# A change to a kernel

A Trainium2 kernel in raw Bass. Each change is traced through the code before it is run; then its result is given, and at the end why.

## The inputs

From the reference program:

~~~python
D_MODEL = 1024
BATCH = 1
SEQ = 256
DEPTH = 2
D_FF = 2816
NORM_EPS = 1e-6
FFN_RES_WEIGHT = 0.5
GM_WIDTH = 512
GM_GROUPS = 4
GM_CHUNK = 128
RET_HEADS = 4
RET_DK = 64
RET_DV = 128
RET_CHUNK = 128
NSA_HEADS = 8
NSA_KV = 2
NSA_REP = NSA_HEADS // NSA_KV
NSA_DH = 64
CMP_LEN = 32
CMP_STRIDE = 16
CMP_HIDDEN = 128
SLC_BLOCK = 64
N_SELECT = 16
WINDOW = 512
Q_BLOCK = 128
N_NSA_BRANCH = 3
N_MIXERS = 3
MIX_WIDTH = 512
IN_SPLITS = (GM_WIDTH, GM_WIDTH, RET_HEADS * RET_DK, RET_HEADS * RET_DK, RET_HEADS * RET_DV, RET_HEADS * RET_DV, NSA_HEADS * NSA_DH, 6 * NSA_KV * NSA_DH, N_NSA_BRANCH * NSA_HEADS)
D_IN = sum(IN_SPLITS)
BIG = 1e9
NEG = -1e30
_first_inputs = first_inputs
_narrow_inputs = first_inputs
GRID_W = 64
HEAD_DIM = 64
BRANCH_WIDTH = 512
N_BRANCHES = 4
FOURIER_GROUPS = 8
FOURIER_GROUP_DIM = BRANCH_WIDTH // FOURIER_GROUPS
GQA_Q_HEADS = 8
GQA_KV_HEADS = 2
MLSTM_HEADS = 4
MLSTM_HEAD_DIM = BRANCH_WIDTH // MLSTM_HEADS
MLSTM_CHUNK = 128
CONV_W = 3
def setup_inputs(seed=0):
    out = dict(first_inputs(seed))
    for name, value in second_inputs(seed + 1).items():
        if name != "x":
            out[name + "_2"] = value
    return out
def setup_inputs(seed=0):
    import zlib
    import numpy as np
    out = dict(_drawn_inputs(seed))
    spreads = {}
    factors = {'norm_mix_g_2': 5.202,
     'qk_norm_g_2': 8.0,
     'mlstm_norm_g_2': 8.0,
     'diff_lambda_2': 3.142,
     'diff_norm_g_2': 8.0,
     'norm_ffn_g_2': 6.305,
     'conv_b_2': 8.0,
     'final_norm_g_2': 2.735}
    for name, (base, spread) in spreads.items():
        noise = np.random.default_rng([zlib.crc32(name.encode()), seed]).standard_normal(out[name].shape)
        drawn = base * np.exp(spread * noise) if base else spread * noise
        out[name] = __import__('jax').numpy.asarray(drawn.astype(out[name].dtype))
    for name, factor in factors.items():
        out[name] = (out[name] * factor).astype(out[name].dtype)
    return out
~~~

## The kernel

This version passes the check below. Parts that the changes do not touch are left out, as marked.

~~~python
import math
from contextlib import ExitStack, contextmanager
import numpy as np
import concourse.bass as bass
from concourse import mybir
F32 = mybir.dt.float32
F32R = mybir.dt.float32r
ALU = mybir.AluOpType
ACT = mybir.ActivationFunctionType
AX = mybir.AxisListType
P = 128
D = 1024
KC = D // P
SEQ = 256
NT = SEQ // P
# ... lines 16 to 25 left out
FFN_TILES = 3 * FFN_PAIRS
# ... lines 27 to 36 left out
STREAM1 = F2_AT + FFN_TILES
BLOCK2_AT = DEPTH * STREAM1
# ... lines 39 to 54 left out
class Phase:
    def __init__(self, nc, ctx, sem_ctx, prefix):
        self.nc, self.ctx, self.sem_ctx, self.prefix, self.all = nc, ctx, sem_ctx, prefix, []
    def sb(self, name, shape, dt=F32):
        return self.ctx.enter_context(self.nc.sbuf_tensor(self.prefix + name, shape, dt))
    def sem(self, name):
        self.all.append(self.sem_ctx.enter_context(self.nc.semaphore(self.prefix + name)))
        return self.all[-1]
    def sem2(self, name):
        return [self.sem(f"{name}{j}") for j in range(2)]
class Core:
    def __init__(self, nc, ctx):
        def sb(name, shape, dt=F32):
            return ctx.enter_context(nc.sbuf_tensor(name, shape, dt))
# ... lines 69 to 77 left out
        self.bank = [ctx.enter_context(nc.psum_tensor(f"bank{i}", [P, 512], F32)) for i in range(8)]
        sem = lambda name: ctx.enter_context(nc.semaphore(name))
# ... lines 80 to 86 left out
        self.ring = None
# ... lines 88 to 95 left out
    def phase(self, name, last_of_layer=False):
        self.phases += 1
        with ExitStack() as ctx:
            sem_ctx = ExitStack()
            ph = Phase(self.nc, ctx, sem_ctx, f"{name}{self.phases}_")
            if self.stale is not None:
                self.clear(self.stale.all)
            yield ph
            if self.stale is not None:
# ... lines 105 to 125 left out
        for ring in (self.raw, self.hi, self.lo, self.landed, self.hi_done, self.lo_done, self.used):
# ... lines 127 to 140 left out
class Ring:
    def __init__(self, k, stream, places, signals):
        self.k, self.stream = k, stream
        self.places = places + [stream.per_layer, stream.per_layer + 1]
        self.before = []
# ... lines 146 to 149 left out
        self.loaded = self.hi = self.lo = 2
    def loads_to(self, sp, n):
        for m in range(self.loaded, min(n, len(self.places))):
            self.k.load(sp, self.stream[self.places[m]], m % 2, m // 2)
            self.loaded = m + 1
# ... lines 155 to 158 left out
    def lo_to(self, eng, n):
        for m in range(self.lo, min(n, len(self.places))):
            self.k.split_lo(eng, m % 2, m // 2)
            self.lo = m + 1
# ... lines 163 to 169 left out
        self.eng, self.sem, self.n = eng, sem, 0
# ... lines 171 to 174 left out
class Stream:
    def __init__(self, tiles, l, start, per_layer):
        self.tiles, self.l, self.start, self.per_layer = tiles, l, start, per_layer
    def __getitem__(self, at):
        return self.tiles[bass.ds(self.l * self.per_layer + (at + self.start), 1), :, :].rearrange("a p n -> (a p) n")
class RootMeanSquare:
# ... lines 181 to 184 left out
    def scalar(self, act, made, values):
        for t in range(NT):
            act.wait_ge(made, values[t])
# ... lines 188 to 194 left out
def norm_phase(k, gain, first=None, loads=(), halve=None):
    nc = k.nc
    ring = k.ring
    with k.phase("norm") as ph:
        xn = ph.sb("xn", [P, NT, D])
        normed, turned, hi_done, lo_done, loaded = (
            ph.sem(n) for n in ("normed", "turned", "hi_done", "lo_done", "loaded"))
        halved, taken = ph.sem("halved"), ph.sem("taken")
        with nc.Block() as block:
            @block.sync
            def _(sp):
                for dst, src in loads:
                    sp.dma_start(dst, src).then_inc(loaded, 16)
                if first:
                    ring.loads_to(sp, 4)
                if loads:
                    sp.wait_ge(loaded, 16 * len(loads))
            @block.scalar
            def _(act):
# ... lines 214 to 220 left out
                if halve is not None:
# ... lines 222 to 258 left out
def ffn_phase(k, stream, base, n0, conv, res, last_of_layer=False):
    nc = k.nc
    N = FFN_PAIRS
    ab = k.bank[0:2]
    acc = k.bank[4:8]
    ring = k.ring
    nth, seen = n0 // 2, ring.before[n0:n0 + 2]
    end = n0 + 2 * N
    with k.phase("ffn", last_of_layer) as ph, k.third_slot(ph):
# ... lines 268 to 280 left out
        with nc.Block() as block:
            @block.sync
            def _(sp):
                def up(i):
                    for j in range(2):
                        k.load(sp, stream[2 * i + (base + j)], j, nth + i)
                def down(i):
                    k.load(sp, stream[i + (base + 2 * N)], 2, i + 1)
# ... lines 289 to 294 left out
                ring.loaded = end
                ring.loads_to(sp, end + (2 if last_of_layer else 4))
            @block.scalar
            def _(act):
                def post(i, j):
                    first = isinstance(i, int) and i == 0
                    act.wait_ge(up_done[j], seen[j] + i + 1)
                    if conv is None:
# ... lines 303 to 331 left out
                ring.hi = end
                ring.hi_to(act, end + 2)
                root.scalar(act, res_done, (2, 4))
            @block.vector
            def _(dve):
                def post(i, j):
                    first = isinstance(i, int) and i == 0
                    if conv is not None:
                        if not first:
                            dve.wait_ge(act_done[j], i)
                        dve.tensor_copy(tap[j][:], conv[:, bass.ds(2 * i + j, 1), :].rearrange("p a b -> p (a b)")
                                        ).then_inc(tap_done[j], 1)
                        dve.wait_ge(tap_done[j], i + 1)
                        dve.wait_ge(mid_done[j], i + 1)
                        dve.scalar_tensor_tensor(out=cv[j][:, 1:SEQ], in0=ab[j][:, 0:SEQ - 1], scalar=tap[j][:, 0:1],
                                                 in1=cv[j][:, 1:SEQ], op0=ALU.mult, op1=ALU.add).then_inc(conv1[j], 1)
                        dve.wait_ge(conv1[j], i + 1)
                        dve.scalar_tensor_tensor(out=cv[j][:, 0:SEQ - 1], in0=ab[j][:, 1:SEQ], scalar=tap[j][:, 2:3],
                                                 in1=cv[j][:, 0:SEQ - 1], op0=ALU.mult, op1=ALU.add
                                                 ).then_inc(conv2[j], 1)
                    dve.wait_ge(act_done[j], i + 1)
                    if not first:
                        dve.wait_ge(glo_done[j], i)
                    dve.tensor_tensor(g[j][:], s1[j][:], ab[j][:, SEQ:2 * SEQ], ALU.mult).then_inc(g_done[j], 1)
                ring.lo_to(dve, n0 + 2)
                post(0, 0)
                k.split_lo(dve, 0, nth + 1)
                post(0, 1)
                k.split_lo(dve, 1, nth + 1)
                with dve.Fori(1, N - 1) as i:
                    k.split_lo(dve, 2, i)
                    post(i, 0)
                    k.split_lo(dve, 0, nth + i + 1)
                    post(i, 1)
                    k.split_lo(dve, 1, nth + i + 1)
                k.split_lo(dve, 2, N - 1)
                post(N - 1, 0)
# ... lines 369 to 381 stand in the diff
                    pool.wait_ge(g_done[j], i + 1)
                    if not (isinstance(i, int) and i == 0):
                        pool.wait_ge(down_done, i)
                    pool.tensor_tensor(g_hi[j][:], g[j][:], zero[:], ALU.add).then_inc(ghi_done[j], 1)
                    pool.wait_ge(ghi_done[j], i + 1)
                    pool.tensor_tensor(g_lo[j][:], g[j][:], g_hi[j][:].bitcast(F32), ALU.subtract
                                       ).then_inc(glo_done[j], 1)
                pool.memset(zero[:], 0.0).then_inc(zeroed, 1)
                pool.wait_ge(zeroed, 1)
                halve(0, 0)
                halve(0, 1)
                with pool.Fori(1, N) as i:
                    halve(i, 0)
                    halve(i, 1)
                root.pool(pool)
            @block.tensor
            def _(pe):
                def up(i, j):
                    if not (isinstance(i, int) and nth + i == 0):
                        pe.wait_ge(k.lo_done[j], nth + i)
                    if not (isinstance(i, int) and i == 0):
                        pe.wait_ge(g_done[j], i)
                    features_major(pe, k, j, 0, ab[j][:, 0:SEQ])
                    last = features_major(pe, k, j, 1, ab[j][:, SEQ:2 * SEQ])
                    last.then_inc(up_done[j], 1)
                def down(i, start, stop):
                    pe.wait_ge(k.lo_done[2], i + 1)
                    for j in range(2):
                        pe.wait_ge(glo_done[j], i + 1)
                        for t in range(NT):
                            for n in range(2):
                                w = slice(j * D + n * 512, j * D + (n + 1) * 512)
                                ts = slice(t * P, (t + 1) * P)
                                last = three_passes(pe, acc[2 * t + n][:], (g_hi[j][:, ts], g_lo[j][:, ts]),
# ... lines 416 to 433 left out
def proj_phase(k, n0, roles, kept):
    nc = k.nc
    ring = k.ring
    n_tiles = len(roles)
    with k.phase("proj") as ph:
# ... lines 439 to 441 left out
        for _, func, _ in roles:
            count[func is not None] += 1
            out_of.append((act_out if func is not None else dve_out, count[func is not None]))
        with nc.Block() as block:
            @block.sync
            def _(sp):
                ring.loads_to(sp, n0 + n_tiles + 3)
                for sem, value in kept:
# ... lines 450 to 468 left out
            def _(act):
                for n, (_, func, out) in enumerate(roles):
                    ring.hi_to(act, n0 + min(n + 2, n_tiles + 1))
                    if func is not None:
# ... lines 473 to 476 left out
            def _(dve):
                for n, (_, func, out) in enumerate(roles):
                    ring.lo_to(dve, n0 + min(n + 2, n_tiles + 1))
                    if func is None:
                        ring.wait_used(dve, n0 + n, 1)
                        dve.tensor_copy(out, out_view(n)).then_inc(dve_out, 1)
                ring.lo_to(dve, n0 + n_tiles + 1)
class Turn:
    def __init__(self, k, ph, y, hi, lo, banks=(0, 1, 2, 3)):
# ... lines 486 to 503 left out
class Merge:
# ... lines 505 to 542 left out
    def spot(self, eng, name, i):
        upto = self.first + sum(self.plan[:i + (name == "pe")])
        self.begin_splits(eng, name)
# ... lines 546 to 549 left out
    def begin_splits(self, eng, name):
        n = self.units[self.first][0]
        if name == "act":
            self.k.ring.hi_to(eng, n + 2)
        elif name == "pool":
            self.k.ring.lo_to(eng, n + 2)
# ... lines 556 to 576 left out
    def gate_out(self, act, u):
        k = self.k
        n, half, b, c, is_gate = self.units[u]
        if is_gate:
# ... lines 581 to 585 left out
            bias = self.half_bias[:, b * KC + c:b * KC + c + 1] if self.half_bias is not None else 0.0
# ... lines 587 to 612 left out
    def split(self, pool, u):
        n, half = self.units[u][:2]
        if half == 1 and u < self.done - 1:
            self.k.ring.lo_to(pool, n + 3)
def gmlp_phase(k, mg, wT_dram, rows_dram, l, uT, v):
# ... lines 618 to 620 left out
    with k.phase("gmlp") as ph:
# ... lines 622 to 630 left out
        with nc.Block() as block:
            @block.sync
            def _(sp):
                sp.dma_start(wT[:], wT_dram[bass.ds(l, 1), :, :].rearrange("a p (g t) -> (a p) g t", g=G)
                             ).then_inc(w_in, 16)
                sp.dma_start(rows[:], rows_dram[bass.ds(l, 1), 0:3 * BW].partition_broadcast(P).rearrange(
# ... lines 637 to 639 left out
            def _(pool):
                mg.begin_splits(pool, "pool")
# ... lines 642 to 689 left out
RET_HEADS = 4
SPAN = 3 * P
def ret_phase(k, mg, rows_dram, l, qT, kT, v, gate, decay):
    nc = k.nc
    y_hi, y_lo = mg.y(1)
    with k.phase("ret") as ph:
# ... lines 696 to 705 left out
        with nc.Block() as block:
            @block.sync
            def _(sp):
                sp.dma_start(rows[:], rows_dram[bass.ds(l, 1), 3 * BW:5 * BW].partition_broadcast(P).rearrange(
# ... lines 710 to 784 left out
NSA_H = 8
NSA_SCALE = 64 ** -0.5
def nsa_cmp_phase(k, mg, dram, l, qT, kcvcT, gates, cbias, y):
    nc = k.nc
    N = 32
    with k.phase("cmp") as ph:
        mg.begin(ph, [2, 2, 0, 1, 1, 1, 0, 1])
        w1 = ph.sb("w1", [P, 2, 16, P])
        pos, w2 = ph.sb("pos", [P, 2, 16]), ph.sb("w2", [P, 192])
        swap = ph.sb("swap", [P, 2, SEQ])
        win = [ph.sb(f"win{i}", [P, 16, 2, 16]) for i in range(2)]
        hid = ph.sb("hid", [P, 2, 2, N])
        hid4 = ph.sb("hid4", [P, 2, 4, N])
        kcT = ph.sb("kcT", [P, N])
        vd = ph.sb("vd", [P, 2, 256])
        sc = ph.sb("sc", [P, NT * NSA_H, N])
        pr = ph.sb("pr", [P, NT * NSA_H, N])
        pT = w1[:, 0, 0:4].rearrange("p a n -> p (a n)")
        m, sm = ph.sb("m", [P, NT * NSA_H]), ph.sb("sm", [P, NT * NSA_H])
        names = ("small_in", "w1_in", "zeroed", "win_ok", "hid_mm", "hid_ok", "rep_ok", "kc_mm", "kc_ok", "sc_mm",
                 "sc_ok", "pr_ok", "pt_mm", "pt_ok", "pv_mm", "chain")
        (small_in, w1_in, zeroed, win_ok, hid_mm, hid_ok, rep_ok, kc_mm, kc_ok, sc_mm, sc_ok, pr_ok, pt_mm, pt_ok,
         pv_mm, chain) = (ph.sem(n) for n in names)
        w1_dram, pos_dram, w2_dram = dram
        with nc.Block() as block:
            @block.sync
            def _(sp):
                for a in range(2):
                    sp.dma_start(swap[64 * a:64 * a + 64], kcvcT[64 - 64 * a:P - 64 * a]).then_inc(small_in, 16)
                sp.dma_start(pos[:], pos_dram[bass.ds(l, 1), :, :].rearrange("a p (i n) -> (a p) i n", i=2)
                             ).then_inc(small_in, 16)
                sp.dma_start(w2[:], w2_dram[bass.ds(l, 1), :, :].rearrange("a p n -> (a p) n")
                             ).then_inc(small_in, 16)
                sp.dma_start(w1[:], w1_dram[bass.ds(l, 1), :, :].rearrange("a p (i j n) -> (a p) i j n", i=2, j=16)
                             ).then_inc(w1_in, 16)
# ... lines 820 to 825 stand in the diff
                pool.memset(vd[:], 0.0).then_inc(zeroed, 1)
                mg.rest(pool, "pool")
            @block.vector
            def _(dve):
                link = Link(dve, chain)
                dve.wait_ge(small_in, 64)
                dve.wait_ge(zeroed, 4)
                for i in range(2):
                    for a in range(2):
                        r = slice(64 * a, 64 * a + 64)
                        for g in range(2):
                            src = kcvcT if g == a else swap
                            tok = src[r, i, :].rearrange("p (n l b) -> p b l n", l=8, b=2)[:, a]
                            for half in range(2):
                                js = slice(8 * half, 8 * half + 8)
                                last = dve.tensor_tensor(win[i][r, js, g, 0:15], tok[:, :, half:half + 15],
                                                         pos[r, i, js].unsqueeze(2).broadcast_to([64, 8, 15]), ALU.add)
                    last.then_inc(win_ok, 1)
                for i in range(1, 5):
                    mg.spot(dve, "dve", i)
                dve.wait_ge(hid_ok, 2)
                dve.tensor_copy(hid4[:], hid[:, 1].unsqueeze(2).broadcast_to([P, 2, 4, N])).then_inc(rep_ok, 1)
                dve.wait_ge(kc_mm, 2)
                dve.tensor_copy(kcT[0:64, :], k.bank[4][0:64, 0:N])
                dve.tensor_copy(kcT[64:P, :], k.bank[4][64:P, N:2 * N]).then_inc(kc_ok, 1)
                for r in range(4):
                    rr = slice(32 * r, 32 * r + 32)
                    last = dve.tensor_copy(vd[rr, :, 64 * r:64 * r + 64],
                                           k.bank[5][rr, 0:P].rearrange("p (g d) -> p g d", g=2))
                last.then_inc(kc_ok, 1)
                dve.wait_ge(sc_mm, 1)
                wide = [P, NT * NSA_H, N]
                for g in range(2):
                    of = lambda a: a[:].rearrange("p (t h) n -> p t (h n)", t=NT)[:, :, 4 * N * g:4 * N * (g + 1)]
                    last = dve.scalar_tensor_tensor(out=of(sc), in0=k.bank[g][:, 0:256].rearrange(
                        "p (t n) -> p t n", t=NT), scalar=NSA_SCALE, in1=of(cbias), op0=ALU.mult, op1=ALU.add)
                link(last)
                link(dve.tensor_reduce(m[:], sc[:], AX.X, ALU.max))
                link(dve.tensor_scalar(m[:], m[:], FLOOR, None, ALU.max))
                dve.tensor_tensor(sc[:], sc[:], m[:].unsqueeze(2).broadcast_to(wide), ALU.subtract).then_inc(sc_ok, 1)
                dve.wait_ge(pr_ok, 1)
                link(dve.tensor_reduce(sm[:], pr[:], AX.X, ALU.add))
                link(dve.tensor_scalar(sm[:], sm[:], 1e-30, None, ALU.max))
                link(dve.reciprocal(m[:], sm[:]))
                link(dve.tensor_tensor(m[:].rearrange("p (t h) -> p t h", t=NT), m[:].rearrange("p (t h) -> p t h", t=NT),
                                       gates[:, :, 0:24].rearrange("p t (h b) -> p t h b", b=3)[:, :, :, 0], ALU.mult))
                for t in range(NT):
                    dve.wait_ge(pv_mm, t + 1)
                    last = dve.tensor_tensor(y[:, t].rearrange("p (h d) -> p h d", h=NSA_H),
                                             k.bank[4 + t][:].rearrange("p (h d) -> p h d", h=NSA_H),
                                             m[:, t * NSA_H:(t + 1) * NSA_H].unsqueeze(2).broadcast_to(
                                                 [P, NSA_H, 64]), ALU.mult)
                link(last)
            @block.scalar
            def _(act):
                act.wait_ge(zeroed, 4)
                mg.spot(act, "act", 1)
                for i in range(2):
                    mg.spot(act, "act", 2 + i)
                    act.wait_ge(hid_mm, i + 1)
                    act.activation(hid[:, i, :, 0:16], k.bank[i][:, 0:32].rearrange("p (g n) -> p g n", g=2),
                                   ACT.Gelu_apprx_tanh).then_inc(hid_ok, 1)
                mg.spot(act, "act", 4)
                mg.spot(act, "act", 5)
                act.wait_ge(sc_ok, 1)
                act.activation(pr[:], sc[:], ACT.Exp).then_inc(pr_ok, 1)
                mg.spot(act, "act", 6)
                act.wait_ge(pt_mm, 1)
                act.activation(pT, k.bank[2][:], ACT.Copy).then_inc(pt_ok, 1)
                mg.rest(act, "act")
            @block.tensor
            def _(pe):
                mg.spot(pe, "pe", 0)
                for i in range(2):
                    mg.spot(pe, "pe", i + 1)
                    pe.wait_ge(win_ok, i + 1)
                    pe.wait_ge(w1_in, 16)
                    for j in range(16):
                        last = pe.matmul(k.bank[i][:, 0:32], w1[:, i, j], win[i][:, j].rearrange("p g n -> p (g n)"),
                                         start=(j == 0), stop=(j == 15))
                    last.then_inc(hid_mm, 1)
                mg.spot(pe, "pe", 3)
                pe.wait_ge(hid_ok, 2)
                pe.wait_ge(small_in, 64)
                pe.matmul(k.bank[4][:, 0:2 * N], w2[:, 0:P], hid[:, 0], start=True, stop=True).then_inc(kc_mm, 1)
                pe.wait_ge(rep_ok, 1)
                for g in range(2):
                    last = pe.matmul(k.bank[5][:, 64 * g:64 * g + 64], hid4[:, g], w2[:, P:P + 64], start=True, stop=True)
                last.then_inc(kc_mm, 1)
                mg.spot(pe, "pe", 4)
                pe.wait_ge(kc_ok, 2)
                for t in range(NT):
# ... lines 918 to 937 left out
def nsa_attn_phase(k, mg, qT, kskwT, vsvw, gates, bias, y):
# ... lines 939 to 941 left out
    with k.phase("nsa") as ph:
# ... lines 943 to 954 left out
        with nc.Block() as block:
# ... lines 956 to 1039 left out
            def _(act):
# ... lines 1041 to 1053 left out
                mg.begin_splits(act, "act")
# ... lines 1055 to 1063 left out
def merge_phase(k, mg):
    nc = k.nc
    ring = k.ring
    out0 = mg.out0
    first_bank = 0
    with k.phase("merge") as ph:
# ... lines 1070 to 1073 left out
        with nc.Block() as block:
# ... lines 1075 to 1091 left out
                                                    (mix_hi[:, 2 * m + j, ts], mix_lo[:, 2 * m + j, ts]),
                                                    (k.hi[slot][:, w], k.lo[slot][:, w]),
                                                    m == 0 and j == 0, m == OUT_TILES - 1 and j == 1)
                            if m == OUT_TILES - 1 and j == 1:
                                last.then_inc(k.used[slot], 1)
                    if m < OUT_TILES - 1:
                        last.then_inc(k.used[slot], 1)
            @block.scalar
            def _(act):
                ring.hi_to(act, out0)
                for half in range(2):
                    ring.hi_to(act, out0 + half + 1)
                    mg.wait_mixed(act, 2 * (half + 1))
                    act.activation(mix_hi[:, 4 * half:4 * half + 4], mg.mix[:, 4 * half:4 * half + 4],
                                   ACT.Copy, scale=0.5).then_inc(mhi_ok, 1)
                ring.hi_to(act, out0 + OUT_TILES + 1)
                root.scalar(act, res_ok, (2, 4))
            @block.vector
            def _(dve):
                ring.lo_to(dve, out0)
                for half in range(2):
                    mg.spot(dve, "dve", half + 1)
                    ring.lo_to(dve, out0 + half + 1)
                    dve.wait_ge(mhi_ok, half + 1)
                    hs = slice(4 * half, 4 * half + 4)
                    dve.scalar_tensor_tensor(out=mix_lo[:, hs], in0=mg.mix[:, hs], scalar=0.5,
                                             in1=mix_hi[:, hs].bitcast(F32), op0=ALU.mult,
                                             op1=ALU.subtract).then_inc(mlo_ok, 1)
                ring.lo_to(dve, out0 + OUT_TILES + 1)
                for t in range(NT):
                    ring.wait_used(dve, out0 + OUT_TILES - 1, t + 1)
                    for c in range(2):
                        xs = k.x[:, t, c * 512:(c + 1) * 512]
                        dve.tensor_tensor(xs, k.bank[first_bank + 2 * t + c][:], xs, ALU.add).then_inc(res_ok, 1)
# ... lines 1126 to 1132 stand in the diff
    with k.phase("start", last_of_layer=True) as ph:
# ... lines 1134 to 1141 stand in the diff
                sp.dma_start(rel[:], rel_dram).then_inc(rel_in, 16)
                sp.dma_start(onehot[:], onehot_dram).then_inc(rel_in, 16)
                for dst, src in pairs:
                    sp.dma_start(dst, src).then_inc(loaded, 16)
                for n in range(2):
# ... lines 1147 to 1152 stand in the diff
                for h in range(DIFF_HEADS):
                    pe.matmul(k.bank[h][:], rel[:, h:h + 1].broadcast_to([32, P]), onehot[:], start=True, stop=True
                              ).then_inc(made, 1)
            @block.vector
            def _(dve):
                for h in range(DIFF_HEADS):
                    dve.wait_ge(made, h + 1)
                    dve.tensor_copy(line[:, h], k.bank[h][:]).then_inc(copied, 1)
                for n in range(2):
                    k.split_lo(dve, n, 1)
            @block.scalar
            def _(act):
# ... lines 1165 to 1177 stand in the diff
                pool.wait_ge(filled, 1)
                root.pool(pool)
def block1_layer(k, l, w, kept, kept_in):
    nc = k.nc
    decay, bias, cbias, all_cols = kept
    ffn1 = [F1_AT + n for n in range(2 * FFN_PAIRS)]
    middle = list(range(PROJ1_AT, F2_AT))
    ffn2 = [F2_AT + n for n in range(2 * FFN_PAIRS)]
    n_proj = len(ffn1)
    stream = Stream(w["tiles"], l, 0, STREAM1)
    k.ring = Ring(k, stream, ffn1 + middle + ffn2,
                  [1] * (n_proj + PROJ1_TILES) + [2] * (BRANCHES1 * MERGE_TILES) + [1] * (OUT_TILES - 1) + [2]
                  + [1] * len(ffn2))
    with ExitStack() as ctx:
        sb = lambda name, shape, dt=F32: ctx.enter_context(nc.sbuf_tensor(name, shape, dt))
        cols, half_bias = sb("cols1", [P, COLS1]), sb("half_bias", [P, BRANCHES1 * KC])
        norm_phase(k, cols[:, C1_FFN1:C1_FFN1 + KC], (cols[:], all_cols[:, bass.ds(l, 1), :].rearrange("p a n -> p (a n)")))
        ffn_phase(k, stream, F1_AT, 0, None, 0.5)
        norm_phase(k, cols[:, C1_MIX:C1_MIX + KC], halve=(half_bias[:], cols[:, C1_BM:C1_BM + BRANCHES1 * KC]))
        with ExitStack() as keep:
            ksb = lambda name, shape, dt=F32: keep.enter_context(nc.sbuf_tensor(name, shape, dt))
            ys = [(ksb(f"y{b}_hi", [P, YC, SEQ], F32R), ksb(f"y{b}_lo", [P, YC, SEQ], F32R)) for b in range(2)]
            gate, mix = ksb("gate1", [P, KC, SEQ]), ksb("mix1", [P, KC, SEQ])
            mg = Merge(k, n_proj + PROJ1_TILES, BRANCHES1, half_bias, gate, mix, ys)
            with ExitStack() as mid:
                psb = lambda name, shape: mid.enter_context(nc.sbuf_tensor(name, shape, F32))
                uT, v = psb("uT", [P, 4, SEQ]), psb("v", [P, NT, BW])
                rqT, rkT = psb("rqT", [P, 2, SEQ]), psb("rkT", [P, 2, SEQ])
                rv, rg = psb("rv", [P, NT, BW]), psb("rg", [P, NT, BW])
                nqT, kcvcT, kskwT = psb("nqT", [P, 4, SEQ]), psb("kcvcT", [P, 2, SEQ]), psb("kskwT", [P, 2, SEQ])
                vsvw, gates, yn = psb("vsvw", [P, NT, 256]), psb("gates", [P, NT, 256]), psb("yn", [P, NT, BW])
                G = ACT.Gelu_apprx_tanh
                proj_phase(k, n_proj, [
                    ("T", G, uT[:, 0:2]), ("T", G, uT[:, 2:4]),
                    ("N", G, v[:, :, 0:256]), ("N", G, v[:, :, 256:512]),
                    ("T", None, rqT[:]), ("T", None, rkT[:]),
                    ("N", None, rv[:, :, 0:256]), ("N", None, rv[:, :, 256:512]),
                    ("N", ACT.Silu, rg[:, :, 0:256]), ("N", ACT.Silu, rg[:, :, 256:512]),
                    ("T", None, nqT[:, 0:2]), ("T", None, nqT[:, 2:4]),
                    ("T", None, kcvcT[:]), ("T", None, kskwT[:]), ("N", None, vsvw[:]),
                    ("N", ACT.Sigmoid, gates[:])], kept_in)
                gmlp_phase(k, mg, w["gm_wT"], w["rows1"], l, uT, v)
                ret_phase(k, mg, w["rows1"], l, rqT, rkT, rv, rg, decay)
                nsa_cmp_phase(k, mg, (w["cmp_w1"], w["cmp_pos"], w["cmp_w2"]), l, nqT, kcvcT, gates, cbias, yn)
                nsa_attn_phase(k, mg, nqT, kskwT, vsvw, gates, bias, yn)
# ... lines 1223 to 1229 stand in the diff
        done, stored = ph.sem("done"), ph.sem("stored")
# ... lines 1231 to 1236 stand in the diff
                        sp.dma_start(out_dram[t * P:(t + 1) * P, :], k.x[:, t]).then_inc(stored, 16)
                    sp.wait_ge(stored, 16 * NT)
            @block.scalar
            def _(act):
                if out_dram is None:
                    root.scalar(act, done, (1, 2))
            @block.gpsimd
            def _(pool):
                if out_dram is None:
                    root.pool(pool)
            @block.vector
            def _(dve):
                for t in range(NT):
                    dve.scalar_tensor_tensor(out=k.x[:, t], in0=k.x[:, t], scalar=k.rstd[:, t:t + 1], in1=grow[:],
                                             op0=ALU.mult, op1=ALU.mult).then_inc(done, 1)
def tables_phase(k, kept, kept_in, ones):
    nc = k.nc
    with k.phase("tables") as ph:
        filled = ph.sem("filled")
        with nc.Block() as block:
            @block.sync
            def _(sp):
                for dst, src in kept:
                    sp.dma_start(dst, src).then_inc(kept_in, 16)
            @block.gpsimd
            def _(pool):
                pool.memset(ones, 1.0).then_inc(filled, 1)
DIFF_HEADS = 4
def fourier_phase(k, mg, aT, dft_feat, dft_seq):
    nc = k.nc
    y_hi, y_lo = mg.y(0)
    with k.phase("fourier") as ph:
        mg.begin(ph, [2, 2, 2, 2])
        out_bank = [k.bank[b] for b in (4, 5, 0, 1)]
# ... lines 1271 to 1317 left out
def gqa_phase(k, mg, qkv, rows, cc, ss):
# ... lines 1319 to 1321 left out
    with k.phase("gqa") as ph:
# ... lines 1323 to 1334 left out
        with nc.Block() as block:
# ... lines 1336 to 1339 left out
            def _(act):
                mg.begin_splits(act, "act")
# ... lines 1342 to 1359 left out
            def _(pool):
                mg.begin_splits(pool, "pool")
# ... lines 1362 to 1464 left out
def mlstm_phase(k, mg, qT, kT, va, og, gt, gbias, sel, far, rows):
    nc = k.nc
    y_hi, y_lo = mg.y(2)
    with k.phase("mlstm") as ph:
# ... lines 1469 to 1490 left out
        with nc.Block() as block:
# ... lines 1492 to 1581 left out
            def _(act):
                mg.begin_splits(act, "act")
# ... lines 1584 to 1661 left out
def diff_phase(k, mg, qT, kT, v, dbias, rows, lam0):
    nc = k.nc
    U = 2 * DIFF_HEADS
    y_hi, y_lo = mg.y(3)
    with k.phase("diff") as ph:
# ... lines 1667 to 1674 left out
        ms, rs = ph.sb("ms", [P, NT * DIFF_HEADS]), ph.sb("rs", [P, NT * DIFF_HEADS])
# ... lines 1676 to 1680 left out
        with nc.Block() as block:
# ... lines 1682 to 1691 left out
            def _(dve):
# ... lines 1693 to 1703 left out
                def soften(u):
# ... lines 1705 to 1707 left out
                    dve.scalar_tensor_tensor(out=sc[u % 2][:], in0=k.bank[u % 2][:].rearrange("p (t s) -> p t s", t=NT),
                                             scalar=64 ** -0.5, in1=dbias[:, u // 2], op0=ALU.mult, op1=ALU.add
# ... lines 1710 to 1727 left out
                for h in range(DIFF_HEADS + 1):
                    if h < DIFF_HEADS:
# ... lines 1730 to 1734 left out
                dve.wait_ge(pv_mm, DIFF_HEADS)
# ... lines 1736 to 1744 left out
                for t in range(NT):
                    last = dve.tensor_tensor(heads(t), heads(t), rs[:, t * DIFF_HEADS:(t + 1) * DIFF_HEADS].unsqueeze(2)
                                             .broadcast_to([P, DIFF_HEADS, P]), ALU.mult)
                link(last)
                for t in range(NT):
                    last = dve.tensor_tensor(heads(t), heads(t), rows[:, R2_DN:R2_DN + P].unsqueeze(1).broadcast_to(
                        [P, DIFF_HEADS, P]), ALU.mult)
# ... lines 1752 to 1754 left out
            def _(act):
                mg.begin_splits(act, "act")
# ... lines 1757 to 1771 left out
                for h in range(DIFF_HEADS + 1):
                    if h < DIFF_HEADS:
# ... lines 1774 to 1784 left out
            def _(pe):
# ... lines 1786 to 1812 left out
                for h in range(DIFF_HEADS + 2):
                    if h + 1 < DIFF_HEADS:
                        qk(2 * h + 2)
                        qk(2 * h + 3)
                    if 1 <= h <= DIFF_HEADS:
# ... lines 1818 to 1824 left out
def block2_layer(k, l, w, dbias, kept, kept_in):
    nc = k.nc
    dft_feat, dft_seq, cc, ss, sel, far, va, all_cols = kept
    middle = list(range(PROJ2_AT, UP_AT))
    ffn = [UP_AT + n for n in range(2 * FFN_PAIRS)]
    stream = Stream(w["tiles"], l, BLOCK2_AT, STREAM2)
    k.ring = Ring(k, stream, middle + ffn,
                  [1] * PROJ2_TILES + [2] * (BRANCHES2 * MERGE_TILES) + [1] * (OUT_TILES - 1) + [2] + [1] * len(ffn))
    with ExitStack() as ctx:
        sb = lambda name, shape, dt=F32: ctx.enter_context(nc.sbuf_tensor(name, shape, dt))
        cols, rows, lam0 = sb("cols2", [P, COLS2]), sb("rows2", [P, ROWS2]), sb("lam0", [P, 2])
        one = lambda name: w[name][bass.ds(l, 1), :, :].rearrange("a p n -> (a p) n")
        norm_phase(k, cols[:, C2_MIX:C2_MIX + KC], (cols[:], all_cols[:, bass.ds(l, 1), :].rearrange("p a n -> p (a n)")), [
            (lam0[:], one("lam0")),
            (rows[:], w["rows2"][bass.ds(l, 1), :].partition_broadcast(P).rearrange("p a n -> p (a n)"))])
        with ExitStack() as keep:
            ksb = lambda name, shape, dt=F32: keep.enter_context(nc.sbuf_tensor(name, shape, dt))
            ys = [(ksb(f"z{b}_hi", [P, YC, SEQ], F32R), ksb(f"z{b}_lo", [P, YC, SEQ], F32R)) for b in range(2)]
            gate, mix = ksb("gate2", [P, KC, SEQ]), ksb("mix2", [P, KC, SEQ])
            mg = Merge(k, PROJ2_TILES, BRANCHES2, None, gate, mix, ys)
            with ExitStack() as mid:
                psb = lambda name, shape: mid.enter_context(nc.sbuf_tensor(name, shape, F32))
                aT, qkv = psb("aT", [P, 4, SEQ]), psb("qkv", [P, NT, 768])
                cqT, ckT, og = psb("cqT", [P, 4, SEQ]), psb("ckT", [P, 4, SEQ]), psb("og", [P, NT, BW])
                dqT, dkT, dv = psb("dqT", [P, 4, SEQ]), psb("dkT", [P, 4, SEQ]), psb("dv", [P, NT, BW])
                gt = psb("gt", [P, SEQ])
                S = ACT.Sigmoid
                proj_phase(k, 0, [
                    ("T", None, aT[:, 0:2]), ("T", None, aT[:, 2:4]),
                    ("N", None, qkv[:, :, 0:256]), ("N", None, qkv[:, :, 256:512]), ("N", None, qkv[:, :, 512:768]),
                    ("T", None, cqT[:, 0:2]), ("T", None, cqT[:, 2:4]), ("T", None, ckT[:, 0:2]), ("T", None, ckT[:, 2:4]),
                    ("N", None, va[:, :, 0:2, 0:P]), ("N", None, va[:, :, 2:4, 0:P]),
                    ("N", S, og[:, :, 0:256]), ("N", S, og[:, :, 256:512]),
                    ("half", None, gt[:]),
                    ("T", None, dqT[:, 0:2]), ("T", None, dqT[:, 2:4]), ("T", None, dkT[:, 0:2]), ("T", None, dkT[:, 2:4]),
                    ("N", None, dv[:, :, 0:256]), ("N", None, dv[:, :, 256:512])], kept_in)
                fourier_phase(k, mg, aT, dft_feat, dft_seq)
                gqa_phase(k, mg, qkv, rows, cc, ss)
                mlstm_phase(k, mg, cqT, ckT, va, og, gt, cols[:, C2_GB:C2_GB + 1], sel, far, rows)
                diff_phase(k, mg, dqT, dkT, dv, dbias, rows, lam0)
            merge_phase(k, mg)
        norm_phase(k, cols[:, C2_FFN:C2_FFN + KC])
        ffn_phase(k, stream, UP_AT, len(middle),
                  cols[:, C2_CONV:C2_CONV + 4 * FCH].rearrange("p (c n) -> p c n", n=4), 1.0, last_of_layer=True)
def program(nc, w, out):
    with ExitStack() as ctx:
# ... lines 1871 to 1877 stand in the diff
            all_cols1 = sb("all_cols1", [P, DEPTH, COLS1])
            cbias, grow1 = sb("cbias", [P, NT * NSA_H, 32]), sb("grow1", [P, D])
            kept1 = [(decay[:], w["decay"].rearrange("p (h s) -> p h s", h=RET_HEADS)),
                     (bias[:], w["bias"].rearrange("p (h s) -> p h s", h=NSA_H)),
                     (cbias[:], w["cbias"].rearrange("p (a n) -> p a n", n=32)),
                     (grow1[:], w["final1"].partition_broadcast(P)),
                     (all_cols2[:], w["cols2"].rearrange("l p n -> p l n"))]
# ... lines 1885 to 1894 stand in the diff
            cc, ss = sb("rope_cos", [P, NT, 64]), sb("rope_sin", [P, NT, 64])
            sel, far, va = sb("sel", [ML_H, ML_H * P]), sb("far", [P, 2, P]), sb("va", [P, NT, ML_H, VA])
            grow2 = sb("grow2", [P, D])
            kept2 = [(dft_feat[:], w["dft_feat"]),
                     (dft_seq[:], w["dft_seq"].rearrange("p (t n) -> p t n", t=NT)),
                     (cc[:], w["rope_cos"].rearrange("p (t n) -> p t n", t=NT)),
                     (ss[:], w["rope_sin"].rearrange("p (t n) -> p t n", t=NT)),
                     (sel[:], w["sel"]), (far[:], w["far"].rearrange("p (d n) -> p d n", d=2)),
                     (grow2[:], w["final2"].partition_broadcast(P))]
            tables_phase(k, kept2, kept_in, va[:, :, :, P:VA])
            with nc.Fori(0, DEPTH) as l:
                block2_layer(k, l, w, dbias, (dft_feat, dft_seq, cc, ss, sel, far, va, all_cols2),
                             [(kept_in, 16 * (len(kept1) + len(kept2))), (dbias_in, 16 * DIFF_HEADS * NT)])
            row_norm_phase(k, grow2, out)
def tile_cols(w):
    K, N = w.shape
    return w.reshape(K // P, P, N // 256, 256).transpose(2, 1, 0, 3).reshape(N // 256, P, K // P * 256)
def tile_up(w):
    return w.reshape(KC, P, 2, FCH, P).transpose(3, 1, 0, 2, 4).reshape(FCH, P, TILE)
def tile_rows(w):
    return w.reshape(-1, 2, P, D).transpose(0, 2, 1, 3).reshape(-1, P, TILE)
def tile_branches(w):
    n = w.shape[0]
    return w.reshape(n, YC, P, 2, BW).transpose(3, 0, 2, 1, 4).reshape(2 * n, P, TILE)
def tile_merge(gates, branches):
    n = branches.shape[0]
    g, b = tile_cols(gates).reshape(n, -1, P, TILE), tile_branches(branches).reshape(2, n, P, TILE).swapaxes(0, 1)
    return np.concatenate([g, b], axis=1).reshape(-1, P, TILE)
def columns(v):
    return np.swapaxes(v.reshape(*v.shape[:-1], -1, P), -1, -2)
def pad_cols(w, n):
    return np.concatenate([w, np.zeros((w.shape[0], n - w.shape[1]), w.dtype)], axis=1)
def layout1(i):
    streams = []
# ... lines 1929 to 1968 left out
def layout2(i):
# ... lines 1970 to 1984 left out
    return {
# ... lines 1986 to 1989 left out
        "rel": i["rel_bias_2"],
        "final1": i["final_norm"], "final2": i["final_norm_g_2"],
    }
def constants2():
# ... lines 1994 to 2004 left out
    rel = np.arange(-SEQ, SEQ)
    n = np.abs(rel)
    large = 8 + (np.log(np.maximum(n, 1).astype(np.float32) / 8) / np.float32(math.log(16)) * 8).astype(np.int32)
    bucket = np.where(rel > 0, 16, 0) + np.where(n < 8, n, np.minimum(large, 15))
    i, j = np.arange(P)[:, None], np.arange(P)[None, :]
    lam = np.array([0.8 - 0.6 * math.exp(-0.3 * l) for l in range(DEPTH)])
    return {
# ... lines 2012 to 2014 left out
        "onehot": f32(np.arange(32)[:, None] == bucket[None, :]),
# ... lines 2016 to 2019 left out
def arrays_of(i):
    a = {"x": i["x"][0], **layout1(i), **layout2(i), **constants1(), **constants2()}
    a["tiles"] = np.concatenate([*a.pop("stream1"), *a.pop("stream2"), np.zeros((2, P, TILE), np.float32)])
# ... lines 2023 to 2037 left out
~~~

## The check

Each version is built for the chip and then run in the instruction-level simulator with its race detector on. The run must end, and the outputs must be finite and agree with the reference within bounds. A version can fail by a data race, a semaphore race, a deadlock, NaN or inf, wrong values, a read of memory that it has not written, or a refusal by the build. The simulator fills memory that was never written with NaN and refuses most reads of bytes that still belong to an earlier tile. The race detector takes semaphore waits and drains, with what follows from them, as order. Queue order serves between TensorE's matmuls and transposes, except in the row-tile case below; on another engine it does not order a compute instruction's write after an earlier compute instruction's read, whatever the distance. It also counts as data races, when nothing orders them, two engines on one PSUM bank and 32-partition quadrant, reads included; two matmuls from different row tiles of one tiling mode into one bank and quadrant; and two Pool instructions in which different Q7 cores both read or both write the same 16 partitions, the cores being counted from each operand's start partition. A wait on an engine's compute instruction covers its earlier compute instructions. Most reads of SBUF or PSUM bytes last written under another tensor's name are refused, padding included.

## Change 1, to the kernel above

~~~diff
--- before.py
+++ after.py
@@ -369,13 +369,14 @@
                 k.split_lo(dve, 2, N)
                 post(N - 1, 1)
                 ring.lo = end
-                ring.lo_to(dve, end + 2)
+                ring.lo_to(dve, end + 1)
                 for t in range(NT):
                     dve.wait_ge(down_done, N + t)
                     for n in range(2):
                         xs = k.x[:, t, n * 512:(n + 1) * 512]
                         dve.scalar_tensor_tensor(out=xs, in0=acc[2 * t + n][:], scalar=res, in1=xs,
                                                  op0=ALU.mult, op1=ALU.add).then_inc(res_done, 1)
+                ring.lo_to(dve, end + 2)
             @block.gpsimd
             def _(pool):
                 def halve(i, j):
@@ -820,6 +821,7 @@
                 mg.loads(sp)
             @block.gpsimd
             def _(pool):
+                mg.begin_splits(pool, "pool")
                 for i in range(2):
                     pool.memset(win[i][:], 0.0).then_inc(zeroed, 1)
                 pool.memset(hid[:], 0.0).then_inc(zeroed, 1)
@@ -1126,7 +1128,7 @@
             @block.gpsimd
             def _(pool):
                 root.pool(pool)
-def start_phase(k, pairs, stream, kept, kept_in, rel, dbias, dbias_in):
+def start_phase(k, pairs, stream, kept, kept_in, rel, line_out):
     nc = k.nc
     W = 2 * SEQ
     rel_dram, onehot_dram, line_dram = rel
@@ -1134,8 +1136,8 @@
         root = RootMeanSquare(k, ph)
         rel, onehot = ph.sb("rel", [32, DIFF_HEADS]), ph.sb("onehot", [32, W])
         line = ph.sb("line", [P, DIFF_HEADS, W])
-        loaded, filled, rel_in, made, copied, stored = (ph.sem(n) for n in (
-            "loaded", "filled", "rel_in", "made", "copied", "stored"))
+        loaded, filled, rel_in, made, copied = (ph.sem(n) for n in (
+            "loaded", "filled", "rel_in", "made", "copied"))
         with nc.Block() as block:
             @block.sync
             def _(sp):
@@ -1147,6 +1149,9 @@
                     k.load(sp, stream[n], n, 1)
                 for dst, src in kept:
                     sp.dma_start(dst, src).then_inc(kept_in, 16)
+                sp.wait_ge(copied, DIFF_HEADS)
+                sp.dma_start(line_dram.rearrange("h p n -> p h n"), line[:]).then_inc(line_out, 16)
+                sp.wait_ge(line_out, 16)
             @block.tensor
             def _(pe):
                 pe.wait_ge(rel_in, 32)
@@ -1165,13 +1170,6 @@
                 root.scalar(act, loaded, (16 * len(pairs),) * NT)
                 for n in range(2):
                     k.split_hi(act, n, 1, 0)
-                act.wait_ge(copied, DIFF_HEADS)
-                act.dma_start(line_dram.rearrange("h p n -> p h n"), line[:]).then_inc(stored, 16)
-                act.wait_ge(stored, 16)
-                for h in range(DIFF_HEADS):
-                    for t in range(NT):
-                        shifted = bass.AP(line_dram.tensor, h * P * W + SEQ - t * P, [[W - 1, P], [1, SEQ]])
-                        act.dma_start(dbias[:, h, t], shifted).then_inc(dbias_in, 16)
             @block.gpsimd
             def _(pool):
                 pool.memset(k.neg_half[:], -0.5).then_inc(filled, 1)
@@ -1223,7 +1221,7 @@
             merge_phase(k, mg)
         norm_phase(k, cols[:, C1_FFN2:C1_FFN2 + KC])
         ffn_phase(k, stream, F2_AT, n_proj + len(middle), None, 0.5, last_of_layer=True)
-def row_norm_phase(k, grow, out_dram=None):
+def row_norm_phase(k, grow, out_dram=None, spread=None):
     nc = k.nc
     with k.phase("rownorm") as ph:
         root = RootMeanSquare(k, ph)
@@ -1231,6 +1229,14 @@
         with nc.Block() as block:
             @block.sync
             def _(sp):
+                if spread is not None:
+                    line_dram, line_out, dbias, dbias_in = spread
+                    W = 2 * SEQ
+                    sp.wait_ge(line_out, 16)
+                    for h in range(DIFF_HEADS):
+                        for t in range(NT):
+                            shifted = bass.AP(line_dram.tensor, h * P * W + SEQ - t * P, [[W - 1, P], [1, SEQ]])
+                            sp.dma_start(dbias[:, h, t], shifted).then_inc(dbias_in, 16)
                 if out_dram is not None:
                     for t in range(NT):
                         sp.wait_ge(done, t + 1)
@@ -1871,7 +1877,7 @@
         k = Core(nc, ctx)
         dbias = ctx.enter_context(nc.sbuf_tensor("dbias", [P, DIFF_HEADS, NT, SEQ], F32))
         all_cols2 = ctx.enter_context(nc.sbuf_tensor("all_cols2", [P, DEPTH, COLS2], F32))
-        kept_in, dbias_in = (ctx.enter_context(nc.semaphore(n)) for n in ("tables_in", "dbias_in"))
+        kept_in, dbias_in, line_out = (ctx.enter_context(nc.semaphore(n)) for n in ("tables_in", "dbias_in", "line_out"))
         with ExitStack() as block:
             sb = lambda name, shape: block.enter_context(nc.sbuf_tensor(name, shape, F32))
             decay, bias = sb("decay", [P, RET_HEADS, SPAN]), sb("bias", [P, NSA_H, SPAN])
@@ -1885,10 +1891,10 @@
             line = nc.dram_tensor("rel_line", [DIFF_HEADS, P, 2 * SEQ], F32).ap()
             start_phase(k, [(k.x[:], w["x"].rearrange("(t p) d -> p t d", p=P)), (k.ident[:], w["ident"]),
                             (all_cols1[:], w["cols1"].rearrange("l p n -> p l n"))],
-                        Stream(w["tiles"], 0, 0, STREAM1), kept1, kept_in, (w["rel"], w["onehot"], line), dbias, dbias_in)
+                        Stream(w["tiles"], 0, 0, STREAM1), kept1, kept_in, (w["rel"], w["onehot"], line), line_out)
             with nc.Fori(0, DEPTH) as l:
                 block1_layer(k, l, w, (decay, bias, cbias, all_cols1), [(kept_in, 16 * len(kept1))])
-            row_norm_phase(k, grow1)
+            row_norm_phase(k, grow1, spread=(line, line_out, dbias, dbias_in))
         with ExitStack() as block:
             sb = lambda name, shape: block.enter_context(nc.sbuf_tensor(name, shape, F32))
             dft_feat, dft_seq = sb("dft_feat", [P, 256]), sb("dft_seq", [P, NT, 2 * SEQ])
~~~

### Trace

1. The diff in order.
 - `ffn_phase`, DVE: `ring.lo_to(dve, end + 2)` becomes `end + 1` before the residual adds, and `end + 2` after them. It touches ring slots 0/1, `acc` banks 4-7, `res_done` and `down_done`.
 - `nsa_cmp_phase`, Pool: `mg.begin_splits(pool, "pool")` is added before the memsets of `win`, `hid` and `vd`, which raise `zeroed`.
 - `start_phase`: the signature changes and `stored` is gone. The store of `line` moves from ACT to SP and raises `line_out`; the eight shifted loads leave.
 - `row_norm_phase`: gains `spread`. SP waits `line_out` and issues the eight loads into `dbias`, with `dbias_in`.
 - `program`: new semaphore `line_out`, and both call sites are changed.

2. `ffn_phase`, DVE tail. `ring.lo = end`, then one tile (m = end, slot `end % 2`) is split. Next come waits for `down_done` N and N+1 with four adds, then tile end+1. Can the delay close a cycle?
 - The adds wait on PE's down products. These need `lo_done[2]` and `glo_done`, all issued earlier on DVE and Pool.
 - ACT runs `ring.hi_to(act, end + 2)` before `root.scalar(act, res_done, (2, 4))`. The high split needs raw data and a free slot, not the low split of that same tile.
 - SP's `ring.loads_to(sp, end + 4)` puts tile end+3 in the raw slot of end+1, so it sits behind the late low split. DVE reaches that split once PE finishes, and nothing PE needs in this phase is a tile past end.
 - With `last_of_layer`, SP stops at `end + 2`, which is the ring's place count, so DVE still ends with both tiles split.
 No loop is found. The two low splits are the same ones as before, only the second is later.

3. `res_done` totals 2 per t and 4 in all, as before. The late split writes `k.lo[slot]` and signals `lo_done`. It does not touch `k.x`, so ACT's squares of `x` meet no new access. This place holds.

4. `start_phase`, SP. The order on SP is now: rel loads, pairs, tile loads, kept loads, `sp.wait_ge(copied, DIFF_HEADS)`, store of `line`, `sp.wait_ge(line_out, 16)`.
 - `copied` reaches 4 from DVE's four `tensor_copy` instructions, each after `made` h+1.
 - `made` comes from PE after `rel_in` 32, and the two loads that raise it are issued on SP before the wait.
 - The store reads `line` after all four copies complete. The buffer is released only at phase end, and SP holds for the full 16.
 The four writes to `line` are therefore covered, and the DRAM bytes have landed. ACT's lost wait on `copied` guarded only the removed store. `k.split_hi` there depends on neither.

5. `row_norm_phase`, SP. `line_out` is made in `program`, outside every `Phase`, so it is not in any `stale.all`. It stays at 16 from the single store, and `sp.wait_ge(line_out, 16)` passes.
 - The Trainium skill's DMA page asks for the first DMA's full completion count before a dependent DMA is issued, and that count is waited for in both places.
 - Bounds: h=3, t=0, p=127, s=255 gives 3·65536 + 256 + 127·511 + 255 = 3·65536 + 65408, under 4·65536. For t=1, p=0 the start is 128, which is not negative.
 - `dbias` is allocated outside both blocks. Eight loads give 128 on `dbias_in`, and block 2 waits for `16 * DIFF_HEADS * NT` = 128.
 Loads in flight at the phase end write only `dbias`. The first reader, `diff_phase`, comes after `proj_phase`, which holds that wait in `kept`. The second call, `row_norm_phase(k, grow2, out)`, leaves `spread` None.

6. `W`, `bass.AP`, `line_dram` and `shifted` are all bound where they are used. `start_phase` no longer names `dbias`. The call passes six positional arguments plus `line_out`, which makes seven with `k`, matching `(k, pairs, stream, kept, kept_in, rel, line_out)`.

7. `nsa_cmp_phase`, Pool. `begin_splits` for "pool" is `self.k.ring.lo_to(eng, n + 2)` with `n = self.units[self.first][0]`. It issues low splits for tiles from `ring.lo` up to n+1. Does this emit anything at this phase's start?
 - `split` tops up only when `half == 1 and u < self.done - 1`, to n+3.
 - Case A: the previous phase ended on half 1 of tile q. The last top-up came at q-1 and left `ring.lo` = q+2. The new phase has n = q+1, so `lo_to(q + 3)` emits one split, of tile q+2.
 - Case B: it ended on half 0 of tile q. `ring.lo` = q+2, n = q, `lo_to(q + 2)` is empty, and the hunk changes nothing.

8. Which case holds? The `gmlp` and `ret` plans are left out. The shown plan `[2, 2, 0, 1, 1, 1, 0, 1]` sums to 8 and `fourier` sums to 8, both even. A branch has 4 gate tiles and 2 product tiles at two signals each, so 12 units. Phases that take whole tiles start on half 0, which is case A. The printed lines make A the likely one without proving it.

9. In case A, what does Pool's split of tile q+2 wait for? The low part is raw minus high, as `g_lo` is `g` minus `g_hi`. So `split_lo` must wait for the high split of the same tile. Its body is left out, but separate `hi_done` and `lo_done` semaphores are cleared together and the arithmetic needs it.

10. Who makes the high part of tile q+2? ACT, through `hi_to`. `begin_splits` for "act" calls `hi_to(eng, n + 2)` at the same point, so ACT's end-of-phase top-up appears to be held back in the same way. In this phase the ACT stream begins:
 - `act.wait_ge(zeroed, 4)`
 - `mg.spot(act, "act", 1)`, which calls `begin_splits` and so `hi_to(q + 3)`.
 The high split of q+2 is thus issued after `zeroed` reaches 4.

11. Who raises `zeroed`? Only Pool: two `win` memsets, one for `hid`, one for `vd`. In the new code all four stand behind `begin_splits`. Running it by hand:
 - Pool sits in the low split of tile q+2, waiting for its high part, with `zeroed` = 0.
 - ACT sits at `zeroed >= 4`, so the high part is not made.
 - DVE sits at `dve.wait_ge(zeroed, 4)`, so `win_ok` stays 0.
 - PE may do its first merge units and then stops at `win_ok`, or earlier for the unsplit tile.
 Nothing else raises `zeroed` or makes that high part. Before the change Pool ran the memsets first and only then `mg.rest(pool, "pool")`, which let ACT go on. The cycle is closed by the two queue orders alone and does not depend on timing.

12. Could `ret_phase` have made the high part already? That would need ACT's top-up, in lines left out of `Merge`, to run one tile further than Pool's. The explicit `begin_splits(act, "act")` in `nsa_attn_phase`, `gqa_phase`, `mlstm_phase` and `diff_phase` speaks against it. So does `begin_splits` treating both engines with the same bound n+2.

13. Weighing. The moved residual order, the `line` store and the shifted loads are all covered by full-count waits. The one serious finding is the Pool/ACT cycle in the first layer's cmp phase: Pool waits for ACT's high split while ACT waits for Pool's memsets. It would be met on every schedule, provided the phase starts on a fresh tile, as the even plans suggest. No other fault is found to compete with it, so the forecast is a hang.

Verdict before the run: it deadlocks (chance of passing: 13 in 100).

### Result

The version deadlocked.

~~~text
DeadlockException: Deadlock detected!
simulate(): machine quiescent with 25 timeline(s) still parked — deadlock:
  core 0 I-10702: parked on SemWait { wait: SyncWait { sync_type: semaphore, id: 105, ant_name: Some("w_lo_done1"), wait_mode: sem_ge_imm, wait_value: Some(24), wait_reg: None }, receive_overhead_ns: 0 }
  core 0 I-3114: parked on SemWait { wait: SyncWait { sync_type: semaphore, id: 103, ant_name: Some("w_hi_done1"), wait_mode: sem_ge_imm, wait_value: Some(24), wait_reg: None }, receive_overhead_ns: 35 }
  core 0 I-3129: parked on SemWait { wait: SyncWait { sync_type: semaphore, id: 190, ant_name: Some("cmp8_zeroed"), wait_mode: sem_ge_imm, wait_value: Some(4), wait_reg: None }, receive_overhead_ns: 7 }
[cut]
~~~

## Trying a fix

Step 11 found this cycle. The cut message shows waits for `w_hi_done1` 24 (likely Pool's low split of tile 49), `cmp8_zeroed` 4, and `w_lo_done1` 24 (likely PE's). ACT must issue its high split before its `zeroed` wait; this keeps Pool's added line.

~~~diff
--- before.py
+++ after.py
@@ -881,4 +881,5 @@
             @block.scalar
             def _(act):
+                mg.begin_splits(act, "act")
                 act.wait_ge(zeroed, 4)
                 mg.spot(act, "act", 1)
~~~

ACT makes the high part before it waits for `zeroed`, so Pool's low split can finish and its four memsets follow. That high split needs only the raw tile and a slot whose last tile belongs to the previous phase. The later `begin_splits` in `mg.spot` finds the tile already issued. The risk is a left-out wait in the split, or a fault in the `dbias` loads or the FFN tail that the deadlock hid; both look small. Chance of passing: 86 in 100.

The patched version passed the check.

The run confirms that ACT's early `begin_splits` ends the deadlock; the patched version was not run on a chip. The patch cures the fault and keeps Pool's added line. It gives up ACT's freedom to reach its `zeroed` wait before that high split. "ACT must issue its high split" is too strong: `begin_splits` placed behind Pool's memsets is another place to mend. What the high split needs was guessed at left-out lines.

## Why change 1 failed

The rule is that no engine may wait for work which another engine issues only behind a wait for something that the first issues after its own wait. It follows from in-order queues and the semaphore waits. Before the change Pool's four memsets stood ahead of its first split in this phase, so `zeroed` needed nothing from ACT.

A chip would hang as well (not run): the cycle consists of unsatisfiable semaphore waits, which the Trainium skill's page on debugging hangs names as a usual cause.

The trace in hindsight. Steps 9 to 11 decided it and hold. Recounts hold too: 65408 as the last offset within h=3, 128 on `dbias_in`, 12 units per branch, a sum of 8 for the phase plan.

Steps 8, 9, 10 and 12 rested on left-out lines: the plans of `gmlp` and `ret`, the body of `split_lo`, and ACT's top-up. The two runs bear the readings out for this phase: a wait on `w_hi_done1` parked, and the patched version, with ACT's splits issued first, passed. Step 11 left open where TensorE stops; the likely reading is the unsplit tile.

The residual reorder and the `line` store and loads, cleared in steps 2 to 5, also stand in the patched version, though no run tested them alone.

To carry over. When work that waits on another engine is put ahead of an instruction which that engine awaits, follow both queues from the phase start and check that the other engine issues its half before its own wait.
